# A change to a kernel

A Trainium2 kernel in raw Bass. Each change is traced through the code before it is run; then its result is given, and at the end why.

## The inputs

From the reference program:

~~~python
D_MODEL = 1024
BATCH = 1
SEQ = 512
DEPTH = 1
DEC_BATCH = 8
DEC_SEQ = 8
PAST_LEN = 4096
PAGE_SIZE = 128
D_MIX = D_MODEL
D_ATTN = D_MIX // 2
D_SSM = D_MIX - D_ATTN
HEAD_DIM = 64
N_HEADS = D_ATTN // HEAD_DIM
N_KV_HEADS = N_HEADS
ATTN_SCALE = HEAD_DIM ** -0.5
Q_BLOCK = 128
FORGET_BIAS_INIT = 3.0
SSM_GROUP = 16
N_SSM_GROUPS = D_SSM // SSM_GROUP
SSM_STATE = 64
DT_MIN = 1e-3
DT_MAX = 1e-1
N_EXPERTS = 64
TOP_K = 8
D_EXPERT = 256
D_SHARED = 256
ROUTE_SCALE = 2.5
ROUTER_BIAS_SCALE = 0.01
MOE_BLOCK = 128
RMS_EPS = 1e-6
IN_SPLITS = (D_ATTN, 2 * D_ATTN, 3 * D_ATTN, 3 * D_ATTN + N_HEADS)
D_IN = 3 * D_ATTN + N_HEADS + D_SSM
kernel_name = 'hymba_fox_s5_moe_step'
~~~

The reference program's inputs, by name, type and shape:

~~~text
x_prompt: float32 [1, 512, 1024]
x_sample: float32 [8, 8, 1024]
cache_k: float32 [1, 320, 128, 8, 64]
cache_v: float32 [1, 320, 128, 8, 64]
cache_logf: float32 [1, 320, 128, 8]
page_table: int32 [8, 32]
state_ssm_re: float32 [1, 8, 32, 64]
state_ssm_im: float32 [1, 8, 32, 64]
norm_mix_w: float32 [1, 1024]
w_in: float32 [1, 1024, 2056]
b_forget: float32 [1, 8]
q_norm_w: float32 [1, 64]
k_norm_w: float32 [1, 64]
lambda_re: float32 [1, 32, 64]
lambda_im: float32 [1, 32, 64]
log_dt: float32 [1, 32]
b_re: float32 [1, 32, 64, 16]
b_im: float32 [1, 32, 64, 16]
c_re: float32 [1, 32, 16, 64]
c_im: float32 [1, 32, 16, 64]
d_skip: float32 [1, 512]
w_glu: float32 [1, 512, 512]
b_glu: float32 [1, 512]
attn_out_norm_w: float32 [1, 512]
ssm_out_norm_w: float32 [1, 512]
w_out: float32 [1, 1024, 1024]
norm_ffn_w: float32 [1, 1024]
w_router: float32 [1, 1024, 64]
router_bias: float32 [1, 64]
w_gate_e: float32 [1, 64, 1024, 256]
w_up_e: float32 [1, 64, 1024, 256]
w_down_e: float32 [1, 64, 256, 1024]
w_gate_s: float32 [1, 1024, 256]
w_up_s: float32 [1, 1024, 256]
w_down_s: float32 [1, 256, 1024]
~~~

## The kernel

This version passes the check below. Parts that the changes do not touch are left out, as marked.

~~~python
import concourse.bass as bass
from concourse import mybir
from contextlib import ExitStack
import numpy as np
F32 = mybir.dt.float32
I32 = mybir.dt.int32
BF16 = mybir.dt.bfloat16
ALU = mybir.AluOpType
ACT = mybir.ActivationFunctionType
AX = mybir.AxisListType
P = 128
D = 1024
SEQ = 512
DEC_B, DEC_S = 8, 8
T_S = DEC_B * DEC_S
T = SEQ + T_S
PT = SEQ // P
TT = PT + 1
KD = D // P
DA = 512
HD = 64
NH = 8
HP = NH // 2
# ... lines 24 to 26 left out
GC = 16
NG = DS // GC
NS = 64
PAGE = 128
NPG = 32
N_POOL = 320
NE = 64
TOPK = 8
DE = 256
D_IN = 3 * DA + NH + DS
EPS = 1e-6
MASKED = -1e30
N_PART = 3
L = 8
# ... lines 41 to 44 left out
def rows(t):
    return P if t < PT else T_S
def cols(t):
    return slice(t * P, t * P + rows(t))
# ... lines 49 to 53 left out
    sb = nc.alloc_sbuf_tensor
    m.ident = sb("ident", [P, P], F32)
    m.ones = sb("ones", [P, P], F32)
    m.tri_incl = sb("tri_incl", [P, P], F32)
    m.tri_strict = sb("tri_strict", [P, P], F32)
# ... lines 59 to 78 left out
def project(nc, a, o, m):
    sb, sem = nc.alloc_sbuf_tensor, m.sem
    m.columns = sb("columns", [P, 32], F32)
# ... lines 82 to 85 left out
    m.mixT = sb("mixT", [P, KA + KS, T], F32)
# ... lines 87 to 98 left out
    m.col = dict(norm_mix=NORM_MIX, norm_ffn=NORM_FFN, mix_out=ATTN_OUT, b_glu=B_GLU, d_skip=D_SKIP)
# ... lines 100 to 104 left out
    with (
        nc.sbuf_tensor("x_in", [P, TT, D], F32) as x_in,
        nc.sbuf_tensor("vec_rows", [32, P], F32) as vec_rows,
        nc.sbuf_tensor("w_in", [P, KD, D_IN], F32) as w_in,
        nc.sbuf_tensor("xn", [P, 2, D], F32) as xn,
        nc.sbuf_tensor("xT", [P, KD, T], F32) as xT,
        nc.sbuf_tensor("qkn", [P, 2, 2, DA], F32) as qkn,
        nc.sbuf_tensor("sq", [P, 2 * DA], F32) as sq,
        nc.sbuf_tensor("stat", [P, 3, TT], F32) as stat,
        nc.sbuf_tensor("hstat", [P, 2, 3, 16], F32) as hstat,
        nc.sbuf_tensor("fl", [P, 3, TT * NH], F32) as fl,
        nc.sbuf_tensor("page_col", [P, 2, 1], I32) as page_col,
        nc.sbuf_tensor("seq_after", [P, P], F32) as seq_after,
        nc.sbuf_tensor("after", [P, 2, NH], F32) as after,
        nc.sbuf_tensor("bias_part", [P, N_PART, 2, NH, PAGE], BF16) as bias_part,
        nc.psum_tensor("tr", [P, 2, 512], F32) as tr,
        nc.psum_tensor("pq", [P, 2, 512], F32) as pq,
        nc.psum_tensor("pv", [P, 512], F32) as pv,
        nc.psum_tensor("pf", [P, 512], F32) as pf,
        nc.psum_tensor("pu", [P, 2, 512], F32) as pu,
    ):
# ... lines 126 to 128 left out
        sumsq_done, ms_done, root_done, xn_done = sem("sumsq"), sem("ms"), sem("root"), sem("xn_done")
# ... lines 130 to 132 left out
        sq_done, v_done, f_done, u_done = sem("sq_done"), sem("v_done"), sem("f_done"), sem("u_done")
# ... lines 134 to 143 left out
        with nc.Block(no_gpsimd_drain=True) as block:
            @block.sync
            def _(sp):
# ... lines 147 to 165 left out
                for t in range(TT):
# ... lines 167 to 175 left out
                    if t >= 2:
                        part = t - 2
                        sp.wait_ge(suffix_done, part + 1)
                        for b in range(DEC_B):
                            s, at = b // 4, (b % 4) * NPG
# ... lines 181 to 193 left out
            def _(act):
# ... lines 195 to 236 left out
                for i in range(2 * KS):
                    c, part = i // 2, i % 2
# ... lines 239 to 261 left out
            def _(dve):
# ... lines 263 to 306 left out
                for t in range(TT):
# ... lines 308 to 323 left out
                    inv = hstat[0:n, b, 0, :].rearrange("p (a h) -> p a h", a=2).unsqueeze(3).to_broadcast((n, 2, NH, HD))
# ... lines 325 to 352 left out
            def _(pe):
# ... lines 354 to 384 left out
                for t in range(TT):
# ... lines 386 to 395 left out
                    else:
# ... lines 397 to 404 left out
                        over_width(pv[0:n, :], n, tok, lambda k: w_in[:, k, 2 * DA:3 * DA]).then_inc(v_mm, 1)
# ... lines 406 to 411 left out
                    over_width(pf[0:n, 0:NH], n, tok, lambda k: w_in[:, k, 3 * DA:3 * DA + NH]).then_inc(f_mm, 1)
                    if t >= 1:
                        transposes(t - 1)
                for c in range(KS):
# ... lines 416 to 418 left out
                    over_width(pu[:, 0, :], P, w, lambda k: xT[:, k, 0:SEQ]).then_inc(u_mm, 1)
                    if c >= 1:
                        pe.wait_ge(u_done, 2 * c)
                    over_width(pu[:, 1, 0:T_S], P, w, lambda k: xT[:, k, SEQ:T]).then_inc(u_mm, 1)
                    if c == 0:
                        transposes(TT - 1)
GRP = 4
FOLD = PAGE // (P // GRP)
PAST = NPG * PAGE
GPS = NPG // GRP
N_GRP = DEC_B * GPS
ROWS = P
LAG = 2
RING = 3
ENG = mybir.EngineType
GB = 4
N_GB = NG // GB
def mixers(nc, a, o, m):
    sem = m.sem
    COLS = GRP * PAGE
# ... lines 439 to 447 left out
    def parts_of(u):
        i, r = divmod(u, 2 * PT)
        t, h = divmod(r, 2)
        return i, t, h, (t + 1) * P
    def block_of(turn, phase):
        b, r = divmod(turn - BLOCK_AT - phase, BLOCK_STEP)
        return b if r == 0 and 0 <= b < N_GB else None
# ... lines 455 to 468 stand in the diff
        head_of = sb("head_of", [NH, HP, 4, DEC_S], F32)
        query_of = sb("query_of", [DEC_S, HP, 4, DEC_S], F32)
# ... lines 471 to 477 stand in the diff
        o_rows = sb("o_rows", [ROWS, P], F32)
        g_max = sb("g_max", [ROWS, N_GRP + DEC_B], F32)
        neg_max = sb("neg_max", [ROWS, DEC_B, GPS + 1], F32)
        fade = sb("fade", [ROWS, DEC_B, GPS], F32)
        g_sum = sb("g_sum", [ROWS, DEC_B, GPS], F32)
        row_sum = sb("row_sum", [ROWS, DEC_B, GPS + 2], F32)
# ... lines 484 to 540 left out
        k_in = [sem(f"k_in{i}") for i in range(RING)]
        v_in = [sem(f"v_in{i}") for i in range(RING)]
# ... lines 543 to 547 left out
        kT_mm, kT_act, kT_dve, sc_mm, max_neg, exp_done, fade_done = (
            sem(x) for x in ("kT_mm", "kT_act", "kT_dve", "sc_mm", "max_neg", "exp_done", "fade_done"))
        pT_mm, pT_sb, v_used, out_taken, o_rows_done, oTs_mm, oTs_taken = (
            sem(x) for x in ("pT_mm", "pT_sb", "v_used", "out_taken", "o_rows_done", "oTs_mm", "oTs_taken"))
        s_mm, max_done, probs_done, t_mm, probsT_done = sem("s_mm"), sem("max_done"), sem("probs_done"), sem("t_mm"), sem("probsT_done")
        inv_done, o_mm, o_done, oT_mm, oT_done = sem("inv_done"), sem("o_mm"), sem("o_done"), sem("oT_mm"), sem("oT_done")
# ... lines 554 to 564 left out
        def pages(sp, cache, place, arrived, n):
            ids = nc.values_load_multi_w_load_instructions(m.page_row[0:1, n * GRP:(n + 1) * GRP], engines=(ENG.SP,), min_val=0, max_val=N_POOL - 1,
                                                         skip_runtime_bounds_check_because="a page table holds numbers of pages of the pool")[1]
            for i in range(GRP):
                sp.dma_start(place[:, i * DA:(i + 1) * DA], cache[0, bass.ds(ids[i], 1)].rearrange("n k h d -> (n k) (h d)")).then_inc(arrived, 16)
        with nc.Block(no_gpsimd_drain=True) as block:
            @block.sync
            def _(sp):
                def key_pages(n):
                    if n >= RING:
                        sp.wait_ge(kT_mm, HP * (n - RING + 1))
                    pages(sp, a["cache_k"], k_places[n % RING], k_in[n % RING], n)
                def value_pages(n):
                    if n == RING - 1:
                        sp.wait_ge(nv_mm, 2)
                    if n >= RING:
                        sp.wait_ge(v_used, n - RING + 1)
                    pages(sp, a["cache_v"], v_places[n % RING], v_in[n % RING], n)
                def bias_rows(q):
                    b, at = divmod(2 * q, GPS)
                    if q >= 2:
                        sp.wait_ge(sc_mm, 2 * q - 2)
                    sp.dma_start(bias[:, q % 2, :], m.bias_scr[b].rearrange("a h g k -> (a h) (g k)")[:, at * COLS:(at + 2) * COLS]).then_inc(bias_in[q % 2], 16)
# ... lines 588 to 595 left out
                for i in range(N_GRP):
                    if i + RING < N_GRP:
                        key_pages(i + RING)
                    if i >= LAG and i + RING - LAG < N_GRP:
# ... lines 600 to 605 stand in the diff
                for i, name in enumerate(("ssm_re_sample", "ssm_im_sample")):
                    sp.dma_start(o[name][0].rearrange("(t b) g p -> (b g) t p", t=2), st_out[:, 1:3, i * NS:(i + 1) * NS]).then_inc(fin_out, 16)
                sp.wait_ge(fin_out, 16 * 4)
# ... lines 609 to 717 left out
            def _(act):
# ... lines 719 to 789 left out
                def gate(c):
# ... lines 791 to 862 left out
            def _(dve):
# ... lines 864 to 891 left out
                def sample_placed(b):
                    dve.wait_ge(oTs_mm, b + 1)
                    oT = ps_out[:, 256:256 + ROWS].rearrange("p (a e q) -> p a e q", a=HP, e=4)
                    for e in range(2):
                        rs = slice(e * HD, e * HD + HD)
                        last = dve.tensor_copy(m.mixT[rs, 0:HP, SEQ + b * DEC_S:SEQ + (b + 1) * DEC_S], oT[rs, :, e, :])
                    last.then_inc(oTs_taken, 1)
# ... lines 899 to 1041 left out
                def scanned(b):
                    dve.drain()
                    for g in range(GB):
                        at = b * GB + g
# ... lines 1046 to 1086 left out
                dve.tensor_scalar(neg_max[:, :, 0], g_max[:, N_GRP:N_GRP + DEC_B], -1.0, None, ALU.mult).then_inc(new_max, 1)
# ... lines 1088 to 1098 left out
                for i, bank in ((0, ps_sc), (1, ps_out)):
                    dve.wait_ge(nv_mm, i + 1)
                    dve.tensor_copy(acc[:, 4 * i:4 * i + 4, :].rearrange("p b n -> p (b n)"), bank[:, :]).then_inc(acc_set, 1)
                for turn in range(TURNS):
                    u, n_out = turn, turn - LAG - 1
                    if 0 <= n_out < N_GRP:
                        gathered(n_out)
                        if n_out % GPS == GPS - 1:
                            finished(n_out // GPS)
                    if turn < N_GRP:
                        kT_copy(turn, 1)
                    if 1 <= turn <= N_GRP:
# ... lines 1111 to 1124 stand in the diff
                        steps()
                    if turn == 7:
                        phasors()
# ... lines 1128 to 1156 left out
            def _(pe):
                def k_transposes(n, j):
# ... lines 1159 to 1165 left out
                    last.then_inc(kT_mm, 1)
                def past_scores(n):
# ... lines 1168 to 1179 left out
                    last.then_inc(sc_mm, 1)
# ... lines 1181 to 1187 left out
                def past_values(n):
                    pe.wait_ge(pT_sb, n + 1)
                    pe.wait_ge(v_in[n % RING], 16 * GRP * (n // RING + 1))
                    if n:
                        pe.wait_ge(out_taken, n)
                    if n > GPS:
                        pe.wait_ge(oTs_taken, (n - 1) // GPS)
                    for e in range(FOLD):
                        for j in range(HP):
                            at = e * ROWS + 32 * j
                            last = pe.matmul(ps_out[32 * j:32 * j + 32, 0:P], pT[:, n % 2, at:at + 32], v_places[n % RING][:, e * DA + j * P:e * DA + (j + 1) * P],
                                             start=(e == 0), stop=(e == FOLD - 1), skip_group_check=True, tile_position=(0, 32 * j))
                    last.then_inc(v_used, 1)
                def rows_transposed(b):
                    pe.wait_ge(o_rows_done, b + 1)
                    pe.wait_ge(out_taken, min(GPS * (b + 1) + 1, N_GRP))
                    pe.transpose(ps_out[:, 256:256 + ROWS], o_rows[:, :], m.ident[:, :]).then_inc(oTs_mm, 1)
# ... lines 1205 to 1246 left out
                def e_block(b):
# ... lines 1248 to 1257 left out
                    for t in range(L - 1):
                        at = GC * (L - 1 - t)
# ... lines 1260 to 1323 left out
                pe.transpose(ps_t[0:T_S, 0:ROWS], p_new[:, :, :].rearrange("p b t -> p (b t)"), m.ident[:, :]).then_inc(pTn_mm, 1)
# ... lines 1325 to 1338 left out
                for turn in range(TURNS):
                    u, n_val = turn, turn - LAG
                    if turn < N_GRP:
                        pe.wait_ge(k_in[turn % RING], 16 * GRP * (turn // RING + 1))
                        k_transposes(turn, 0)
                        k_transposes(turn, 1)
                    if 0 <= n_val < N_GRP:
                        past_transposes(n_val)
                    if 1 <= turn <= N_GRP:
                        past_scores(turn - 1)
# ... lines 1349 to 1354 stand in the diff
                        scores(u)
                    if 2 <= u < UNITS + 2:
                        values(u - 2)
                    if block_of(turn, 5) is not None:
                        y_block(block_of(turn, 5))
                    if block_of(turn, 1) is not None:
                        e_block(block_of(turn, 1))
                    if block_of(turn, 0) is not None:
# ... lines 1363 to 1372 stand in the diff
                        pe.wait_ge(glu_loaded, 16)
                        pe.wait_ge(z_done, KS)
                        pe.wait_ge(fin_sb, 1)
                        for c in range(KS):
                            for k in range(KS):
                                last = pe.matmul(ps_c[:, c * T_S:(c + 1) * T_S], w_glu[:, k, c * P:(c + 1) * P], z[:, k, SEQ:T], start=(k == 0), stop=(k == KS - 1))
# ... lines 1379 to 1384 left out
BLK = 32
QUAD = P // BLK
PAIRED, TRIPLE = 4, 8
MAX_BLK = QUAD * (T * TOPK // P + NE) + 2 * PAIRED + 3 * TRIPLE + QUAD
TAB = 4 * P
# ... lines 1390 to 1392 left out
RING_W = 4
def registers(nc, engine, table, at, n, low, high):
    return nc.values_load_multi_w_load_instructions(table[0:1, bass.ds(at, n)], engines=(engine,), min_val=low, max_val=high)[1]
def load_gate_up(sp, a, m, e, s):
    for i, name in enumerate(("w_gate_e", "w_up_e")):
        sp.dma_start(m.w_gu[:, s, i, :, :], a[name][0, bass.ds(e, 1)].rearrange("e (p k) n -> p (e k) n", k=KD)).then_inc(m.w_in[s], 16)
def load_down(sp, a, m, e, s):
    sp.dma_start(m.w_dn[:, s, :, :], a["w_down_e"][0, bass.ds(e, 1)].rearrange("e (p j) n -> p (e j) n", j=2)).then_inc(m.w_in[s], 16)
def mix_and_route(nc, a, o, m):
    sem = m.sem
    m.h_dram = nc.dram_tensor("h_dram", (T, D), F32, kind="Internal").ap()
    m.parts = nc.dram_tensor("parts_dram", (T * TOPK, D), F32, kind="Internal").ap()
    psb = nc.alloc_sbuf_tensor
    m.xres = psb("xres", [P, TT, D], F32)
    m.pos = psb("pos", [P, TT, NE], F32)
    m.pick = psb("pick", [P, TT, NE, N_COL], mybir.dt.bfloat16)
    m.exp_tab = psb("exp_tab", [1, TAB], I32)
    m.use_tab = psb("use_tab", [1, TAB // QUAD, 2], I32)
# ... lines 1411 to 1423 stand in the diff
        h_row, xn = m.w_dn[:, 0], m.w_dn[:, 1]
        st = sb("st_f", [P, 3, TT], F32)
        score = sb("score", [P, TT, NE], F32)
        biased = sb("biased", [P, TT, NE], F32)
        top = sb("top", [P, TT, 8], F32)
        mask = sb("mask", [P, TT, NE], F32)
        gate = sb("gate", [P, TT, NE], F32)
        rest = sb("rest", [P, TT, NE], F32)
        part = sb("part", [P, TT, NE], F32)
        gsum = sb("gsum", [P, 2, TT], F32)
        v_rest = m.v[:, :, :].rearrange("p t n -> p (t n)")[:, 2 * T:2 * T + 2 * TT * NE].rearrange("p (a t e) -> p a t e", a=2, e=NE)
        ranked, fresh = v_rest[:, 0], v_rest[:, 1]
        tok_i = sb("tok_r", [P, 3, TT], I32)
        tok_f = sb("tok_rf", [P, 4, TT], F32)
# ... lines 1438 to 1446 left out
        found = m.ssm_rows[:, n_hits:n_hits + (2 * TAB // P + 2) * NE].rearrange("p (i e) -> p i e", e=NE)
        entry = sb("entry", [P, 2 * TAB // P + 2], F32)
        free_i = sb("free_i", [1, NE], I32)
        order_i = sb("order_i", [1, TAB // QUAD], I32)
        ps = scope.enter_context(nc.psum_tensor("ps_e8", [P, 8, 512], F32))
# ... lines 1452 to 1460 stand in the diff
        r_mm, score_done, mask_done, rank_mm, cum_done, exp_mm = (
            sem(x) for x in ("r_mm", "score_done", "mask_done", "rank_mm", "cum_done", "exp_mm"))
        gu_mm, silu_done, act_done, dn_mm, acc_done = (sem(x) for x in ("gus_mm", "silu_s", "act_s", "dns_mm", "acc_done"))
        iota_done, tables_done, x_again = sem("iota_done"), sem("tables_done"), sem("x_again")
        with nc.Block(no_gpsimd_drain=True) as block:
            @block.sync
            def _(sp):
# ... lines 1468 to 1483 stand in the diff
                sp.wait_ge(tables_done, 1)
                first = registers(nc, mybir.EngineType.SP, m.load_tab, 0, RING_W, 0, NE - 1)
                for s in range(RING_W - 1):
# ... lines 1487 to 1489 left out
                sp.wait_ge(gu_mm, 2)
# ... lines 1491 to 1494 left out
            def _(pool):
# ... lines 1496 to 1498 left out
                pool.iota(blk_no[:, :], [[P, TAB // P]], base=0, channel_multiplier=1, allow_small_or_imprecise_dtypes=True)
                pool.iota(exp_row[:, :], [[1, NE]], base=0, channel_multiplier=0, allow_small_or_imprecise_dtypes=True)
                pool.drain()
                pool.memset(fresh[:, :, 0:1], 0.0)
                pool.drain()
# ... lines 1504 to 1516 stand in the diff
                    if t + 1 < TT:
                        act.wait_ge(h_done, t)
# ... lines 1519 to 1521 left out
                act.wait_ge(r_mm, TT)
                act.activation(score[:, 0:PT, :].rearrange("p t e -> p (t e)"), ps[:, 7, 0:PT * NE], ACT.Sigmoid)
                act.activation(score[0:T_S, PT, :], ps[0:T_S, 7, PT * NE:TT * NE], ACT.Sigmoid).then_inc(score_done, 1)
                for f in range(2):
                    act.wait_ge(gu_mm, f + 1)
                    b = 4 * f
                    act.activation(actT[:, f, 0:SEQ], ps[:, b, :], ACT.Silu)
                    act.activation(actT[:, f, SEQ:T], ps[:, b + 1, 0:T_S], ACT.Silu).then_inc(silu_done, 1)
# ... lines 1530 to 1553 stand in the diff
                    dve.reciprocal(st[0:n, 0, t:t + 1], st[0:n, 2, t:t + 1])
                    if t >= 2:
                        dve.wait_ge(tr_mm, 2 * (t - 1))
                    dve.drain()
                    dve.tensor_scalar(xn[0:n, t % 2, :], m.xres[0:n, t, :], st[0:n, 0, t:t + 1], None, ALU.mult).then_inc(xn2, 1)
                    dve.drain()
                    tt(h_row[0:n, t % 2, :], xn[0:n, t % 2, :], ffn_row[0:n, :], ALU.mult).then_inc(h_done, 1)
                    for half in range(2):
                        dve.wait_ge(tr_mm, 2 * t + half + 1)
                        c = m.col["norm_ffn"] + 4 * half
                        w = m.columns[:, c:c + 4].unsqueeze(2).to_broadcast((P, 4, n))
                        tt(hT[:, 4 * half:4 * half + 4, cols(t)], ps[:, half, :].rearrange("p (k n) -> p k n", n=P)[:, :, 0:n], w, ALU.mult).then_inc(hT_done, 1)
                over_experts = lambda x: x.unsqueeze(2).to_broadcast((P, TT, NE))
# ... lines 1567 to 1587 left out
                tt(mask[:, :, :], rest[:, :, :], biased[:, :, :], ALU.is_lt).then_inc(mask_done, 1)
                dve.drain()
                tt(gate[:, :, :], score[:, :, :], mask[:, :, :], ALU.mult)
                dve.tensor_tensor_scan(ranked[:, :, :].rearrange("p t e -> p (t e)"), fresh[:, :, :].rearrange("p t e -> p (t e)"),
# ... lines 1592 to 1616 stand in the diff
                N2, N3, W2, W3, B3, B4, O3, O4 = (n_f[:, i:i + 1] for i in range(8))
                run = lambda out, x: dve.tensor_tensor_scan(out, m.ones[:, 0:NE], x, 0.0, ALU.mult, ALU.add)
                dve.wait_ge(rank_mm, 1)
                dve.tensor_copy(count, ps[:, 3, TT * NE:(TT + 1) * NE])
                ts(cnt_i[:, 0, :], ps[:, 3, TT * NE:(TT + 1) * NE], float(P - 1), None, ALU.add)
# ... lines 1622 to 1695 left out
                dve.tensor_reduce(entry[:, :], found[:, :, :], AX.X, ALU.add).then_inc(cum_done, 1)
# ... lines 1697 to 1705 left out
                ts(loop_f[:, 4:5], loop_f[:, 3:4], float(2 * QUAD - 1), n_f[0:1, 5:6], ALU.add, ALU.add)
                dve.drain()
                dve.tensor_copy(m.loop_tab[:, 2:3], loop_f[:, 4:5])
                dve.drain()
                ts(m.loop_tab[:, 3:4], m.loop_tab[:, 2:3], QUAD.bit_length(), None, ALU.arith_shift_right)
                dve.wait_ge(exp_mm, 1)
                lanes = ps[0:1, 3, 0:TAB].rearrange("o (s j) -> o s j", j=QUAD)[:, :, QUAD - 1]
                dve.tensor_copy(m.load_tab[:, :], ps[0:1, 1, 0:NE])
                ts(free_i[:, :], ps[0:1, 1, P:P + NE], float(QUAD - 1), None, ALU.add)
                dve.tensor_copy(order_i[:, :], lanes)
                dve.tensor_copy(m.exp_tab[:, :], ps[0:1, 7, 0:TAB])
                dve.drain()
                dve.sem_inc(tables_done, 1)
# ... lines 1719 to 1724 stand in the diff
                dve.drain()
                for t in range(TT):
                    n = rows(t)
                    dve.wait_ge(dn_mm, t + 1)
# ... lines 1729 to 1743 stand in the diff
                    for half in range(2):
                        if t >= 1:
                            pe.wait_ge(hT_done, 2 * (t - 1) + half + 1)
                        for j in range(4):
# ... lines 1748 to 1798 stand in the diff
                    n = rows(t)
                    if t >= 2:
                        pe.wait_ge(acc_done, t - 1)
                    for half in range(2):
# ... lines 1803 to 1806 left out
def experts(nc, a, o, m):
    sem = m.sem
# ... lines 1809 to 1812 left out
    with ExitStack() as scope:
        sb = lambda *args: scope.enter_context(nc.sbuf_tensor(*args))
        w_gu, w_dn, w_in = m.w_gu, m.w_dn, m.w_in
# ... lines 1816 to 1830 left out
        gate = sb("gate_e", [P, 2], F32)
# ... lines 1832 to 1841 left out
        gu_mm, silu_done, a_done, aT_mm, aT_done = (sem(x) for x in ("gu_mm", "silu_e", "a_done", "aT_mm", "aT_done"))
        dn_mm, y_act, y_dve, gate_done = (sem(x) for x in ("dn_mm_e", "y_act", "y_dve", "gate_e"))
        part_in = [sem(f"part_in{c}") for c in range(RING_W + RING_W // 2)]
# ... lines 1845 to 1847 left out
        with nc.Block(no_gpsimd_drain=True) as block:
            @block.sync
            def _(sp):
# ... lines 1851 to 1854 left out
                for e in range(RING_W, NE):
# ... lines 1856 to 1859 left out
                    sp.wait_ge(gu_mm, free[s])
# ... lines 1861 to 1866 left out
                sp.wait_ge(w_in[RING_W - 1], 48 * (NE // RING_W))
# ... lines 1868 to 1948 left out
            def _(dve):
# ... lines 1950 to 1952 left out
                def select(n):
# ... lines 1954 to 1956 left out
                    for j in range(QUAD):
                        at = slice(j * BLK, (j + 1) * BLK)
# ... lines 1959 to 2007 left out
            def _(pe):
                n_two, n_three = registers(nc, ENG.PE, m.loop_tab, 0, 2, 1, MAX_LOOPS)
                n_loops = loops(ENG.PE)
                def find(n):
# ... lines 2012 to 2015 left out
                    for t in range(TT):
                        for j in range(QUAD):
                            at = slice(j * BLK, (j + 1) * BLK)
# ... lines 2019 to 2073 left out
                with pe.Fori(n_three, n_loops) as i:
                    for u in range(2):
                        step = i * 2 + u
                        needed, at = registers(nc, ENG.PE, use_tab, step * 2, 2, 0, NE)
                        needed = nc.s_assert_within(needed, 1, NE)
                        at = nc.s_assert_within(at, 0, RING_W - 1)
# ... lines 2080 to 2095 left out
    def sem(name):
        m.sems.append(nc.alloc_semaphore(name))
        return m.sems[-1]
    m.sem = sem
# ... lines 2100 to 2123 left out
~~~

## The check

Each version is built for the chip and then run in the instruction-level simulator with its race detector on. The run must end, and the outputs must be finite and agree with the reference within bounds. A version can fail by a data race, a semaphore race, a deadlock, NaN or inf, wrong values, a read of memory that it has not written, or a refusal by the build. The simulator fills memory that was never written with NaN and refuses most reads of bytes that still belong to an earlier tile.

## Change 1, to the kernel above

~~~diff
--- before.py
+++ after.py
@@ -455,14 +455,19 @@
     def skip_of(turn):
         k, r = divmod(turn - SKIP_AT + 2 * BLOCK_STEP * (KS - 1), 2 * BLOCK_STEP)
         return k if r == 0 and 0 <= k < KS else None
+    PLACE, KT = FOLD * DA, 2 * HP * COLS
+    ring = nc.alloc_sbuf_tensor("ring", [P, 2 * RING * PLACE + KT], F32)
+    m.w_gu = ring[:, :].rearrange("p (s g k n) -> p s g k n", g=2, k=KD, n=DE)
+    m.w_out = ring[:, 0:KD * D].rearrange("p (k n) -> p k n", k=KD)
+    m.w_gu_s = m.w_gu[:, RING_W - 1].rearrange("p g k n -> p (g k n)").rearrange("p (k n) -> p k n", k=KD)
+    m.w_out_in, m.ws_in = nc.alloc_semaphore("w_out_in"), nc.alloc_semaphore("ws_in")
     with ExitStack() as scope:
         sb = lambda *args: scope.enter_context(nc.sbuf_tensor(*args))
         ps = lambda *args: scope.enter_context(nc.psum_tensor(*args))
         flat = lambda x: x[:, :, :].rearrange("p a n -> p (a n)")
-        k_ring = sb("k_ring", [P, RING, FOLD * DA], F32)
-        v_ring = sb("v_ring", [P, RING, FOLD * DA], F32)
-        k_places = [k_ring[:, i, :] for i in range(RING)]
-        v_places = [v_ring[:, i, :] for i in range(RING)]
+        k_places = [ring[:, i * PLACE:(i + 1) * PLACE] for i in range(RING)]
+        kT_grp = ring[:, RING * PLACE:RING * PLACE + KT].rearrange("p (i j n) -> p i j n", i=2, j=HP)
+        v_places = [ring[:, (RING + i) * PLACE + KT:(RING + i + 1) * PLACE + KT] for i in range(RING)]
         bias = sb("bias", [N_PART * NH, 2, 2 * COLS], BF16)
         part_rows = sb("part_rows", [N_PART * NH, HP, 4, DEC_S], F32)
         part_of = sb("part_of", [N_PART * NH, HP, 4, DEC_S], BF16)
@@ -471,7 +476,6 @@
         neg_cn = sb("neg_cn", [T_S, NH], F32)
         neg_cnT = sb("neg_cnT", [NH, T_S], F32)
         q_rows = sb("q_rows", [P, DEC_B, HP, 4, DEC_S], F32)
-        kT_grp = sb("kT_grp", [P, 2, HP, COLS], F32)
         p_grp = sb("p_grp", [ROWS, 2, COLS], F32)
         pT = sb("pT", [P, 2, FOLD * ROWS], F32)
         acc = sb("acc", [ROWS, DEC_B, P], F32)
@@ -600,6 +604,12 @@
                         value_pages(i + RING - LAG)
                     if i >= 2 and i % 2 == 0 and i + 2 < N_GRP:
                         bias_rows(i // 2 + 1)
+                sp.wait_ge(kT_mm, HP * N_GRP)
+                sp.wait_ge(sc_mm, N_GRP)
+                sp.dma_start(m.w_out, a["w_out"][0].rearrange("(k p) n -> p k n", p=P)).then_inc(m.w_out_in, 16)
+                sp.wait_ge(v_used, N_GRP - 1)
+                for i, name in enumerate(("w_gate_s", "w_up_s")):
+                    sp.dma_start(m.w_gu_s[:, :, i * DE:(i + 1) * DE], a[name][0].rearrange("(k p) n -> p k n", p=P)).then_inc(m.ws_in, 16)
                 sp.wait_ge(fin_sb, 1)
                 sp.dma_start(o["ssm_re_prompt"][0, 0], st_out[0:NG, 0, 0:NS]).then_inc(fin_out, 16)
                 sp.dma_start(o["ssm_im_prompt"][0, 0], st_out[0:NG, 0, NS:P]).then_inc(fin_out, 16)
@@ -1111,14 +1121,14 @@
                         past_maximum(turn - 1)
                     if turn < N_GRP:
                         kT_copy(turn, 3)
+                    if n_out >= GPS and n_out % GPS == 0:
+                        sample_placed(n_out // GPS - 1)
                     if turn >= 4 and turn % 2 == 0 and turn // 2 - 2 < UNITS // 2:
                         placed(turn // 2 - 2)
                     if u < UNITS:
                         maximum(u)
                     if 1 <= u <= UNITS:
                         inverse(u - 1)
-                    if n_out >= GPS and n_out % GPS == 0:
-                        sample_placed(n_out // GPS - 1)
                     if 1 <= u <= UNITS:
                         transposed(u - 1)
                     if turn == 4:
@@ -1349,6 +1359,10 @@
                     if turn < N_GRP:
                         k_transposes(turn, 2)
                         k_transposes(turn, 3)
+                    if n_val > GPS and (n_val - 1) % GPS == 0:
+                        rows_transposed((n_val - 1) // GPS - 1)
+                    if 0 <= n_val < N_GRP:
+                        past_values(n_val)
                     if turn >= 4 and turn % 2 == 0 and turn // 2 - 2 < UNITS // 2:
                         out_transpose(turn // 2 - 2)
                     if u < UNITS:
@@ -1363,10 +1377,6 @@
                         w_block(block_of(turn, 0))
                     if 1 <= u <= UNITS:
                         p_transposes(u - 1)
-                    if n_val > GPS and (n_val - 1) % GPS == 0:
-                        rows_transposed((n_val - 1) // GPS - 1)
-                    if 0 <= n_val < N_GRP:
-                        past_values(n_val)
                     if turn == SKIP_AT - 2:
                         last_states()
                     if turn == SKIP_AT + 1:
@@ -1411,13 +1421,11 @@
     m.load_tab = psb("load_tab", [1, NE], I32)
     m.free_tab = psb("free_tab", [1, NE], I32)
     m.loop_tab = psb("loop_tab", [1, 4], I32)
-    m.w_gu = psb("w_gu", [P, RING_W, 2, KD, DE], F32)
     m.w_dn = psb("w_dn", [P, RING_W, 2, D], F32)
     m.w_in = [nc.alloc_semaphore(f"w_in_e{s}") for s in range(RING_W)]
     with ExitStack() as scope:
         sb = lambda *args: scope.enter_context(nc.sbuf_tensor(*args))
-        w_out = m.w_gu[:, 0:2].rearrange("p s g k n -> p (s g k n)").rearrange("p (k n) -> p k n", k=8)
-        w_gu_s = m.w_gu[:, 3].rearrange("p g k n -> p (g k n)").rearrange("p (k n) -> p k n", k=KD)
+        w_out, w_gu_s = m.w_out, m.w_gu_s
         w_dn_s = m.w_dn[:, 3]
         w_router = sb("w_router", [P, KD, NE], F32)
         ffn_row = m.w_dn[:, 2, 0, :]
@@ -1452,9 +1460,9 @@
         sq = (m.kT, m.qT)
         hT = m.mixT
         actT = m.uT
-        inv = m.v[:, :, :].rearrange("p t n -> p (t n)")[:, 0:2 * T].rearrange("p (a n) -> p a n", a=2)
-        w_in_e, ws_in, misc_in = sem("w_out_in"), sem("ws_in"), sem("misc_in")
-        sq_done, ms_mm, ms_done, root_done, mix_done = (sem(x) for x in ("sqe", "ms_mm", "mse", "roote", "mix_done"))
+        inv = sb("inv_mix", [P, 3, 2 * TT], F32)
+        ws_dn_in, misc_in = sem("ws_dn_in"), sem("misc_in")
+        sq_done, added, ms_mm, ms_done, root_done, mix_done = (sem(x) for x in ("sqe", "sq_added", "ms_mm", "mse", "roote", "mix_done"))
         o_mm, x1_done, ss_done, ms2, root2, xn2, tr_mm, hT_done, h_done = (
             sem(x) for x in ("oe_mm", "x1_done", "ss_e", "ms2", "root2", "xn2", "tr_e", "hT_done", "h_done"))
         h_out = [sem("h_out0"), sem("h_out1")]
@@ -1468,16 +1476,13 @@
                 for t in range(TT):
                     rows_in = a["x_prompt"][0, t * P:(t + 1) * P, :] if t < PT else a["x_sample"].rearrange("b s d -> (b s) d")
                     sp.dma_start(m.xres[0:rows(t), t, :], rows_in).then_inc(x_again, 16)
-                sp.dma_start(w_out[:, :, :], a["w_out"][0].rearrange("(k p) n -> p k n", p=P)).then_inc(w_in_e, 16)
+                sp.dma_start(ffn_row[:, :], a["norm_ffn_w"][0].partition_broadcast(P)).then_inc(misc_in, 16)
                 sp.dma_start(w_router[:, :, :], a["w_router"][0].rearrange("(k p) n -> p k n", p=P)).then_inc(misc_in, 16)
-                sp.dma_start(w_gu_s[:, :, 0:DE], a["w_gate_s"][0].rearrange("(k p) n -> p k n", p=P)).then_inc(ws_in, 16)
-                sp.dma_start(w_gu_s[:, :, DE:2 * DE], a["w_up_s"][0].rearrange("(k p) n -> p k n", p=P)).then_inc(ws_in, 16)
-                sp.dma_start(w_dn_s[:, :, :], a["w_down_s"][0].rearrange("(k p) n -> p k n", p=P)).then_inc(ws_in, 16)
-                sp.dma_start(ffn_row[:, :], a["norm_ffn_w"][0].partition_broadcast(P)).then_inc(misc_in, 16)
+                sp.dma_start(w_dn_s[:, :, :], a["w_down_s"][0].rearrange("(k p) n -> p k n", p=P)).then_inc(ws_dn_in, 16)
                 for t in range(TT):
                     sp.wait_ge(h_done, t + 1)
                     sp.dma_start(m.h_dram[t * P:t * P + rows(t), :], h_row[0:rows(t), t % 2, :]).then_inc(h_out[t % 2], 16)
-                sp.wait_ge(o_mm, TT)
+                sp.wait_ge(o_mm, 2 * TT)
                 sp.wait_ge(tr_mm, 2 * TT)
                 sp.wait_ge(h_out[0], 16 * 3)
                 sp.wait_ge(h_out[1], 16 * 2)
@@ -1504,13 +1509,14 @@
                 pool.sem_inc(iota_done, 1)
             @block.scalar
             def _(act):
-                for i in range(2):
-                    act.activation(sq[i][:, :, :], m.mixT[:, 4 * i:4 * i + 4, :], ACT.Square).then_inc(sq_done, 1)
+                for k in range(8):
+                    act.activation(sq[k // 4][:, k % 4, :], m.mixT[:, k, :], ACT.Square).then_inc(sq_done, 1)
                 act.wait_ge(ms_done, 1)
-                act.activation(inv, inv, ACT.Sqrt).then_inc(root_done, 1)
+                act.activation(inv[:, 1, 0:2 * PT], inv[:, 0, 0:2 * PT], ACT.Sqrt)
+                act.activation(inv[0:T_S, 1, 2 * PT:], inv[0:T_S, 0, 2 * PT:], ACT.Sqrt).then_inc(root_done, 1)
                 for t in range(TT):
                     n = rows(t)
-                    act.wait_ge(x1_done, t + 1)
+                    act.wait_ge(x1_done, 2 * t + 2)
                     act.activation(h_row[0:n, t % 2, :], m.xres[0:n, t, :], ACT.Square, accum_out=st[0:n, 0, t:t + 1]).then_inc(ss_done, 1)
                     act.wait_ge(ms2, t + 1)
                     act.activation(st[0:n, 2, t:t + 1], st[0:n, 1, t:t + 1], ACT.Sqrt).then_inc(root2, 1)
@@ -1530,24 +1536,31 @@
             @block.vector
             def _(dve):
                 tt = dve.tensor_tensor
+                for i in range(2):
+                    for k in range(4 * i, 4 * i + 4):
+                        c = m.col["mix_out"] + k
+                        dve.wait_ge(sq_done, k + 1)
+                        dve.tensor_scalar(m.mixT[:, k, :], m.mixT[:, k, :], m.columns[:, c:c + 1], None, ALU.mult).then_inc(mix_done, 1)
+                    tt(sq[i][:, 0:2, :], sq[i][:, 0:2, :], sq[i][:, 2:4, :], ALU.add)
+                    dve.drain()
+                    tt(sq[i][:, 0, :], sq[i][:, 0, :], sq[i][:, 1, :], ALU.add).then_inc(added, 1)
                 dve.wait_ge(ms_mm, 1)
-                for i in range(2):
-                    dve.tensor_scalar(inv[:, i, 0:SEQ], ps[:, i, :], 1.0 / DA, EPS, ALU.mult, ALU.add)
-                    last = dve.tensor_scalar(inv[:, i, SEQ:T], ps[:, 2, i * T_S:(i + 1) * T_S], 1.0 / DA, EPS, ALU.mult, ALU.add)
-                last.then_inc(ms_done, 1)
+                dve.tensor_scalar(inv[:, 0, 0:2 * PT], ps[:, 6, 0:2 * PT], 1.0 / DA, EPS, ALU.mult, ALU.add)
+                dve.tensor_scalar(inv[0:T_S, 0, 2 * PT:], ps[0:T_S, 6, 2 * PT:2 * TT], 1.0 / DA, EPS, ALU.mult, ALU.add).then_inc(ms_done, 1)
                 dve.wait_ge(root_done, 1)
-                dve.reciprocal(inv, inv)
-                dve.drain()
-                for k in range(8):
-                    c = m.col["mix_out"] + k
-                    dve.scalar_tensor_tensor(m.mixT[:, k, :], m.mixT[:, k, :], m.columns[:, c:c + 1], inv[:, k // 4, :],
-                                             ALU.mult, ALU.mult).then_inc(mix_done, 1)
+                dve.reciprocal(inv[:, 2, 0:2 * PT], inv[:, 1, 0:2 * PT])
+                dve.reciprocal(inv[0:T_S, 2, 2 * PT:], inv[0:T_S, 1, 2 * PT:])
                 dve.wait_ge(misc_in, 32)
                 dve.wait_ge(x_again, 16 * TT)
                 for t in range(TT):
                     n = rows(t)
-                    dve.wait_ge(o_mm, t + 1)
-                    tt(m.xres[0:n, t, :], m.xres[0:n, t, :], ps[0:n, 3 + 2 * (t % 2):5 + 2 * (t % 2), :].rearrange("p a n -> p (a n)"), ALU.add).then_inc(x1_done, 1)
+                    for half in range(2):
+                        x1 = m.xres[0:n, t, half * 512:(half + 1) * 512]
+                        dve.wait_ge(o_mm, 2 * t + half + 1)
+                        for i in range(2):
+                            dve.drain()
+                            last = dve.scalar_tensor_tensor(x1, ps[0:n, 2 + 2 * half + i, :], inv[0:n, 2, 2 * t + i:2 * t + i + 1], x1, ALU.mult, ALU.add)
+                        last.then_inc(x1_done, 1)
                     dve.wait_ge(ss_done, t + 1)
                     dve.tensor_scalar(st[0:n, 1, t:t + 1], st[0:n, 0, t:t + 1], 1.0 / D, EPS, ALU.mult, ALU.add).then_inc(ms2, 1)
                     dve.wait_ge(root2, t + 1)
@@ -1592,25 +1605,6 @@
                                        mask[:, :, :].rearrange("p t e -> p (t e)"), 0.0, ALU.mult, ALU.add)
                 dve.drain()
                 dve.tensor_reduce(gsum[:, 0, :], gate[:, :, :], AX.X, ALU.add)
-                tt(m.pick[:, :, :, 3], over_experts(tok_f[:, 3, :]), ranked[:, :, :], ALU.subtract)
-                dve.drain()
-                dve.reciprocal(gsum[:, 1, :], gsum[:, 0, :])
-                dve.tensor_scalar(gate[:, :, :], gate[:, :, :], 2.5, None, ALU.mult)
-                dve.drain()
-                tt(gate[:, :, :], gate[:, :, :], over_experts(gsum[:, 1, :]), ALU.mult)
-                dve.drain()
-                dve.tensor_copy(m.pick[:, :, :, 4], gate[:, :, :])
-                dve.drain()
-                tt(rest[:, :, :], gate[:, :, :], m.pick[:, :, :, 4], ALU.subtract)
-                dve.drain()
-                dve.tensor_copy(m.pick[:, :, :, 5], rest[:, :, :])
-                dve.drain()
-                tt(part[:, :, :], rest[:, :, :], m.pick[:, :, :, 5], ALU.subtract)
-                dve.drain()
-                dve.tensor_copy(m.pick[:, :, :, 6], part[:, :, :])
-                dve.wait_ge(silu_done, 1)
-                tt(actT[:, 0, 0:SEQ], actT[:, 0, 0:SEQ], ps[:, 2, :], ALU.mult)
-                tt(actT[:, 0, SEQ:T], actT[:, 0, SEQ:T], ps[:, 1, 64:64 + T_S], ALU.mult).then_inc(act_done, 1)
                 (count, n_big, in2, r2, of2, in3, r3, of3, of4, r4, b4, end, order, first, tmp, tmp2) = (cnt[:, i, :] for i in range(16))
                 stt = dve.scalar_tensor_tensor
                 ts = dve.tensor_scalar
@@ -1719,6 +1713,25 @@
                 ts(m.free_tab[:, :], free_i[:, :], QUAD.bit_length() - 1, None, ALU.arith_shift_right)
                 ts(m.use_tab[:, :, 0], order_i[:, :], 1.0, None, ALU.add)
                 ts(m.use_tab[:, :, 1], order_i[:, :], RING_W - 1, None, ALU.bitwise_and)
+                tt(m.pick[:, :, :, 3], over_experts(tok_f[:, 3, :]), ranked[:, :, :], ALU.subtract)
+                dve.drain()
+                dve.reciprocal(gsum[:, 1, :], gsum[:, 0, :])
+                dve.tensor_scalar(gate[:, :, :], gate[:, :, :], 2.5, None, ALU.mult)
+                dve.drain()
+                tt(gate[:, :, :], gate[:, :, :], over_experts(gsum[:, 1, :]), ALU.mult)
+                dve.drain()
+                dve.tensor_copy(m.pick[:, :, :, 4], gate[:, :, :])
+                dve.drain()
+                tt(rest[:, :, :], gate[:, :, :], m.pick[:, :, :, 4], ALU.subtract)
+                dve.drain()
+                dve.tensor_copy(m.pick[:, :, :, 5], rest[:, :, :])
+                dve.drain()
+                tt(part[:, :, :], rest[:, :, :], m.pick[:, :, :, 5], ALU.subtract)
+                dve.drain()
+                dve.tensor_copy(m.pick[:, :, :, 6], part[:, :, :])
+                dve.wait_ge(silu_done, 1)
+                tt(actT[:, 0, 0:SEQ], actT[:, 0, 0:SEQ], ps[:, 2, :], ALU.mult)
+                tt(actT[:, 0, SEQ:T], actT[:, 0, SEQ:T], ps[:, 1, 64:64 + T_S], ALU.mult).then_inc(act_done, 1)
                 dve.wait_ge(silu_done, 2)
                 tt(actT[:, 1, 0:SEQ], actT[:, 1, 0:SEQ], ps[:, 6, :], ALU.mult)
                 tt(actT[:, 1, SEQ:T], actT[:, 1, SEQ:T], ps[:, 5, 64:64 + T_S], ALU.mult).then_inc(act_done, 1)
@@ -1729,15 +1742,6 @@
                     tt(m.xres[0:n, t, :], m.xres[0:n, t, :], ps[0:n, 2 * (t % 2):2 * (t % 2) + 2, :].rearrange("p a n -> p (a n)"), ALU.add).then_inc(acc_done, 1)
             @block.tensor
             def _(pe):
-                for i in range(2):
-                    pe.wait_ge(sq_done, i + 1)
-                    for k in range(4):
-                        pe.matmul(ps[:, i, :], m.ones[:, :], sq[i][:, k, 0:SEQ], start=(k == 0), stop=(k == 3))
-                    for k in range(4):
-                        last = pe.matmul(ps[:, 2, i * T_S:(i + 1) * T_S], m.ones[:, :], sq[i][:, k, SEQ:T], start=(k == 0), stop=(k == 3))
-                last.then_inc(ms_mm, 1)
-                pe.wait_ge(w_in_e, 16)
-                pe.wait_ge(ms_done, 1)
                 def transposes(t):
                     n = rows(t)
                     pe.wait_ge(xn2, t + 1)
@@ -1748,51 +1752,77 @@
                             k = 4 * half + j
                             last = pe.transpose(ps[:, half, j * P:j * P + n], xn[0:n, t % 2, k * P:(k + 1) * P], m.ident[0:n, 0:n])
                         last.then_inc(tr_mm, 1)
-                pe.wait_ge(mix_done, 8)
+                def mean_squares():
+                    pe.wait_ge(added, 2)
+                    for t in range(TT):
+                        for i in range(2):
+                            last = pe.matmul(ps[0:rows(t), 6, 2 * t + i:2 * t + i + 1], sq[i][:, 0, cols(t)], m.ones[:, 0:1], start=True, stop=True)
+                    last.then_inc(ms_mm, 1)
+                def router(t):
+                    pe.wait_ge(hT_done, 2 * t + 2)
+                    for k in range(KD):
+                        last = pe.matmul(ps[0:rows(t), 7, t * NE:(t + 1) * NE], hT[:, k, cols(t)], w_router[:, k, :], start=(k == 0), stop=(k == KD - 1))
+                    last.then_inc(r_mm, 1)
+                def ranks():
+                    pe.wait_ge(mask_done, 1)
+                    for t in range(TT + 1):
+                        tiles = range(min(t + 1, TT))
+                        for s in tiles:
+                            last = pe.matmul(ps[:, 3, t * NE:(t + 1) * NE], (m.tri_strict if s == t else m.ones)[0:rows(s), :], mask[0:rows(s), s, :],
+                                             start=(s == 0), stop=(s == tiles[-1]))
+                    last.then_inc(rank_mm, 1)
+                def entries():
+                    pe.wait_ge(cum_done, 1)
+                    for c in range(2 * TAB // P + 2):
+                        bank, at = ((7, c), (3, c - TAB // P), (6, c - 2 * TAB // P))[c // (TAB // P)]
+                        last = pe.matmul(ps[0:1, bank, at * P:(at + 1) * P], entry[:, c:c + 1], m.ident[:, :], start=True, stop=True)
+                    last.then_inc(exp_mm, 1)
+                def shared(f, i, ks, part):
+                    for k in ks:
+                        w = w_gu_s[:, k, i * DE + f * P:i * DE + (f + 1) * P]
+                        if part == 0:
+                            last = pe.matmul(ps[:, 4 * f + 2 * i, :], w, hT[:, k, 0:SEQ], start=(k == 0), stop=(k == KD - 1))
+                        else:
+                            last = pe.matmul(ps[:, 4 * f + 1, i * 64:i * 64 + T_S], w, hT[:, k, SEQ:T], start=(k == 0), stop=(k == KD - 1))
+                    return last
+                pe.wait_ge(m.w_out_in, 16)
                 for t in range(TT):
                     n = rows(t)
-                    if t >= 2:
-                        pe.wait_ge(x1_done, t - 1)
                     for half in range(2):
-                        for k in range(8):
-                            last = pe.matmul(ps[0:n, 3 + 2 * (t % 2) + half, :], m.mixT[:, k, cols(t)], w_out[:, k, half * 512:(half + 1) * 512],
-                                             start=(k == 0), stop=(k == 7))
-                    last.then_inc(o_mm, 1)
+                        if t >= 1:
+                            pe.wait_ge(x1_done, 2 * (t - 1) + half + 1)
+                        for i in range(2):
+                            for k in range(4 * i, 4 * i + 4):
+                                if t == 0 and half == 0:
+                                    pe.wait_ge(mix_done, k + 1)
+                                last = pe.matmul(ps[0:n, 2 + 2 * half + i, :], m.mixT[:, k, cols(t)], w_out[:, k, half * 512:(half + 1) * 512],
+                                                 start=(k % 4 == 0), stop=(k % 4 == 3))
+                        last.then_inc(o_mm, 1)
+                        if t == 0 and half == 0:
+                            mean_squares()
                     if t >= 1:
                         transposes(t - 1)
+                    if t == 1:
+                        pe.wait_ge(misc_in, 32)
+                    if t >= 2:
+                        router(t - 2)
                 transposes(TT - 1)
-                pe.wait_ge(misc_in, 32)
-                pe.wait_ge(hT_done, 2 * TT)
-                for t in range(TT):
-                    n = rows(t)
-                    for k in range(KD):
-                        last = pe.matmul(ps[0:n, 7, t * NE:(t + 1) * NE], hT[:, k, cols(t)], w_router[:, k, :], start=(k == 0), stop=(k == KD - 1))
-                    last.then_inc(r_mm, 1)
-                pe.wait_ge(ws_in, 48)
-                for f in range(2):
-                    if f == 1:
-                        pe.wait_ge(mask_done, 1)
-                        for t in range(TT + 1):
-                            tiles = range(min(t + 1, TT))
-                            for s in tiles:
-                                last = pe.matmul(ps[:, 3, t * NE:(t + 1) * NE], (m.tri_strict if s == t else m.ones)[0:rows(s), :], mask[0:rows(s), s, :],
-                                                 start=(s == 0), stop=(s == tiles[-1]))
-                        last.then_inc(rank_mm, 1)
-                    for i, bank in ((0, 4 * f), (1, 4 * f + 2)):
-                        for k in range(KD):
-                            w = w_gu_s[:, k, i * DE + f * P:i * DE + (f + 1) * P]
-                            pe.matmul(ps[:, bank, :], w, hT[:, k, 0:SEQ], start=(k == 0), stop=(k == KD - 1))
-                        for k in range(KD):
-                            w = w_gu_s[:, k, i * DE + f * P:i * DE + (f + 1) * P]
-                            last = pe.matmul(ps[:, 4 * f + 1, i * 64:i * 64 + T_S], w, hT[:, k, SEQ:T], start=(k == 0), stop=(k == KD - 1))
-                        if f == 1 and i == 0:
-                            pe.wait_ge(act_done, 1)
-                            pe.wait_ge(cum_done, 1)
-                            for c in range(2 * TAB // P + 2):
-                                bank, at = ((7, c), (3, c - TAB // P), (1, c - 2 * TAB // P))[c // (TAB // P)]
-                                final = pe.matmul(ps[0:1, bank, at * P:(at + 1) * P], entry[:, c:c + 1], m.ident[:, :], start=True, stop=True)
-                            final.then_inc(exp_mm, 1)
-                    last.then_inc(gu_mm, 1)
+                router(TT - 2)
+                router(TT - 1)
+                pe.wait_ge(m.ws_in, 32)
+                shared(0, 0, range(0, KD // 2), 0)
+                ranks()
+                shared(0, 0, range(KD // 2, KD), 0)
+                shared(0, 0, range(KD), 1)
+                shared(0, 1, range(KD), 0)
+                shared(0, 1, range(KD), 1).then_inc(gu_mm, 1)
+                entries()
+                shared(1, 0, range(KD), 0)
+                shared(1, 0, range(KD), 1)
+                pe.wait_ge(tables_done, 1)
+                shared(1, 1, range(KD), 0)
+                shared(1, 1, range(KD), 1).then_inc(gu_mm, 1)
+                pe.wait_ge(ws_dn_in, 16)
                 pe.wait_ge(act_done, 2)
                 pe.wait_ge(tables_done, 1)
                 for t in range(TT):
~~~

### Trace

1. The hunks, in order.
 - Mixers: one persistent `ring`; `m.w_gu`, `m.w_out`, `m.w_gu_s`, `k_places`, `kT_grp` and `v_places` become views of it. `m.w_out_in` and `m.ws_in` are new. The old `kT_grp` goes.
 - SP prefetches `w_out`, `w_gate_s` and `w_up_s` at the end of mixers.
 - DVE `sample_placed`, PE `rows_transposed` and `past_values` move earlier in a turn.
 - `mix_and_route`: `w_gu` is no longer allocated; `inv` is a new small tile; semaphores are renamed and `added` is new.
 - SP drops three loads; the waits change to `o_mm >= 2*TT`.
 - ACT does eight squares and column-form roots.
 - DVE scales `mixT` first, adds squares, and applies `inv` at the residual add.
 - DVE: the pick block and first shared product move after the tables.
 - PE is rewritten as `mean_squares`, `router`, `ranks`, `entries` and `shared`, in banks 0 to 7.

2. Ring sizes. FOLD = 128/32 = 4, `PLACE` = 2048, COLS = 512, `KT` = 4096. The total is 6*2048 + 4096 = 16384 floats, equal to 4*2*8*256 for `m.w_gu`. Keys are 0..6143, kT 6144..10239, values 10240..16383. The old tiles summed to the same 64 KiB, so growth is only `inv`, 120 bytes a partition.

3. Does the `w_out` prefetch overwrite live data? It covers 0..8191: three key places and kT slot 0. SP waits `kT_mm >= HP * N_GRP` = 256 (four increments for each of 64 groups) and `sc_mm >= 64`, the last score read of kT. Closed by these two waits.

4. Does the `w_gu_s` prefetch overwrite a value place? It covers 12288..16383, which is places 1 and 2. The last users are groups 61 (61%3 = 1) and 62 (62%3 = 2). `v_used >= 63` means groups 0..62 are finished; group 63 uses place 0 at 10240..12287, outside the write. Closed.

5. Can the moved PE work hang? Take turn 11: n_val = 9, n_out = 8. PE `rows_transposed(0)` waits `out_taken >= 9`; DVE does `gathered(8)` first in turn 11, from `past_values(8)` of turn 10. `past_values(9)` waits `oTs_taken >= 1`; DVE `sample_placed(0)` now follows `kT_copy(turn, 3)` and needs only `oTs_mm`. At the end, turn 67 has n_val = 65 and the minimum gives 64. This cycle does not close. Where ACT raises `pT_sb` is in left-out lines.

6. Mixing. ACT squares k, then `sq_done` reaches k+1; DVE waits k+1 before scaling `mixT[:, k, :]`, so the read precedes the overwrite. The adds follow k = 3 or 7, with a drain between, and `added` reaches 2. PE waits `added >= 2`, and writes columns 0..9 of bank 6. For t = 4 only 64 partitions are written, and `inv[0:T_S, ..]` reads only those. `dve.drain()` separates the reciprocals from their use as scalars.

7. Output banks. Half 0 uses banks 2 and 3, half 1 uses 4 and 5. PE at t = 1, half 0 waits `x1_done >= 1`; at t = 4, half 1 it waits 8. DVE raises 2t+half+1 after its second add, and waits `o_mm` with the same number. SP's final wait of 10 matches ten increments. `hT` overwrites `mixT[:, :, cols(t)]` only after `tr_mm`, which PE issues behind the output matmuls of tile t+1. Each `scalar_tensor_tensor` has one PSUM tensor, which the Trainium skill's PSUM page allows. Sound.

8. Router and shared. `router` runs for t = 0..4 in bank 7, each after `hT_done >= 2t+2`; `misc_in >= 32` counts the two remaining loads. `shared(0, 0, ..)` starts bank 0 after `hT_done >= 10`, so the transpose readers are finished. `ranks()` splits that accumulation but writes bank 3, so bank 0's bits stay. `m.ws_in >= 32` counts two loads, `ws_dn_in` one.

9. `entries()`. The bank choice is now `((7, c), (3, c - TAB // P), (6, c - 2 * TAB // P))`. With TAB = 512, c = 0..3 goes to bank 7, 4..7 to bank 3, and 8, 9 to bank 6, columns 0..127 and 128..255. Before, c = 8 and 9 went to bank 1.

10. Who reads c = 8 and 9? After `dve.wait_ge(exp_mm, 1)`, lines outside every hunk read `dve.tensor_copy(m.load_tab[:, :], ps[0:1, 1, 0:NE])` and `ts(free_i[:, :], ps[0:1, 1, P:P + NE], ...)`. These still name bank 1. The other two readers name 3 and 7, and match. Could something else place the tables in bank 1? PE writes it in `transposes` (half 1) and in `shared(0, i, .., 1)`, nowhere else in this stage.

11. What bank 1 holds then. Columns 0..63 hold the shared gate projection of 64 sample tokens in partition 0; columns 128..191 hold the transposed normalized rows of tile 4. Both are finite signed values, not expert numbers. `load_tab` becomes small integers, some very probably negative; `free_tab` becomes about 0 or 1.

12. Consequence. After `tables_done`, SP does `registers(..., m.load_tab, 0, RING_W, 0, NE - 1)`, which declares 0..63 and passes no skip of the runtime bounds check, unlike `pages`. A negative entry violates it, or indexes `a["w_gate_e"]` before its start. If the first four happen to be in range, `experts` goes on to entries 4..63, where negatives are almost sure. Should none be refused, wrong experts are loaded, and early `free[s]` releases permit overwriting of weights in use.

13. A side question: do ACT and DVE meet in bank 1? ACT's Silu of `ps[:, b + 1, 0:T_S]` has no order with DVE's bank 1 read, since `silu_done` is now waited later. The PSUM page counts reads against reads as a collision, so an overlap is possible, though the `cum_done` path probably comes later.

14. The moved pick block uses `gate`, `rest`, `part` and `ranked`; whether the left-out middle reuses them is not shown. `act_done >= 2` still covers both products.

15. Forecast. The prefetch and mixing reorder hold. The certain fault is the bank move in `entries()` with its two readers left at bank 1: expert indices are garbage on every schedule. The first symptom is most likely an expert index outside 0..63, refused as out of bounds; wrong values, or a race, rank next.

Verdict before the run: it reads memory that it has not written, or goes out of bounds (chance of passing: 4 in 100).

### Result

The version failed with a data race.

~~~text
PsumBankConflict: PSUM bank conflict (core 0): DVE READ(ps_e8) and the earlier Activation READ(ps_e8) both use PSUM bank 1, partitions 0-31, and nothing orders them: the earlier instruction is Activation instruction #602 and engine DVE is only synchronized with Activation instructions through #600.
Prior Instruction I-12815 : ACT Activation out=[dt.float32@uT_set+512:[[2304, 128], [1, 64]]] in=[dt.float32@ps_e8_set+512:[[4096, 128], [1, 64]], 0, 1, 0] func=ActivationFunctionType.Silu  update:S[silu_s]++1
Current Instruction I-13095 : DVE TensorCopy wait:S[exp_mm]>=1 out=[dt.int32@load_tab_set:[[64, 1], [1, 64]]] in=[dt.float32@ps_e8_set+512:[[4096, 1], [1, 64]]] 
~~~

## Trying a fix

Steps 10 and 13 found it: I-13095, the `load_tab` copy after `exp_mm`, reads bank 1 beside I-12815, ACT's Silu #602, while DVE is synchronized only through #600. Both readers of entries 8 and 9 must name bank 6.

~~~diff
--- before.py
+++ after.py
@@ -1705,6 +1705,6 @@
                 dve.wait_ge(exp_mm, 1)
                 lanes = ps[0:1, 3, 0:TAB].rearrange("o (s j) -> o s j", j=QUAD)[:, :, QUAD - 1]
-                dve.tensor_copy(m.load_tab[:, :], ps[0:1, 1, 0:NE])
-                ts(free_i[:, :], ps[0:1, 1, P:P + NE], float(QUAD - 1), None, ALU.add)
+                dve.tensor_copy(m.load_tab[:, :], ps[0:1, 6, 0:NE])
+                ts(free_i[:, :], ps[0:1, 6, P:P + NE], float(QUAD - 1), None, ALU.add)
                 dve.tensor_copy(order_i[:, :], lanes)
                 dve.tensor_copy(m.exp_tab[:, :], ps[0:1, 7, 0:TAB])
~~~

Bank 6 is where `entries()` puts both rows, at columns 0 and 128. PE next writes it in `shared(1, 1, ..)`, behind `tables_done`, and ACT's first Silu pair uses only banks 0 and 1. The patch adds no wait and no space. The remaining risk is a second fault hidden so far: the pick block now runs after left-out lines that might reuse `gate`, `rest` or `ranked`. That seems unlikely. Chance of passing: 88 in 100.

The patched version passed the check.

The pass confirms that with both readers on bank 6 no other fault shows, so the hidden fault feared for the moved pick block did not appear; the patched version was not run on a chip. The patch cures the fault, adds no wait and gives up no part of the change. Returning `entries()` to bank 1 would also need an order behind the first Silus and the first shared product.

## Why change 1 failed

The deciding rule, from the message and the Trainium skill's PSUM page, is that unordered accesses by two engines to one bank and quadrant conflict, reads included.

Before the change, DVE waited `silu_done` ≥ 1 for its first shared product, ahead of the tables, and PE waited `act_done` ≥ 1 before the entry matmuls. The change moved the first below the tables and dropped the second.

A chip would be harmed: without the repair the tables hold projection and transpose data on every schedule. A collision would also need overlap in time (not run).

The trace in hindsight. Step 13 named the pair that the message reports, but the forecast failed in weighing it. The step set it aside with "the `cum_done` path probably comes later", assuming that timing matters. The checker asks for an order: no wait in the printed lines leads from the Silu's `silu_done` to the `load_tab` copy, and the message shows that the left-out DVE lines hold none either.

Step 15 put the index refusal first. The printed order shows otherwise: the bank 1 read comes before `sem_inc(tables_done, 1)`, and SP's `registers` follows that wait, so the conflict is met earlier.

Of the waits on `act_done`, step 14 looked only at the one for 2, and it never listed the deleted `pe.wait_ge(act_done, 1)`.

Step 10's "nowhere else in this stage" is false. DVE's last adds read `ps[0:n, 2 * (t % 2):2 * (t % 2) + 2, :]` after `dn_mm`, so the down projection also fills bank 1 for even t. PE reaches it only after `tables_done`, so the step's conclusion about the tables stands.

The wrong table values of steps 11 and 12 are real by the code, but no run showed them. The patched version lacks both faults, since it reads bank 6.

To carry over. When a matmul's output moves to another PSUM bank, check that every reader moved with it. When a wait is moved or deleted, check which accesses of two engines to one PSUM bank and quadrant it kept in order, reads against reads included, by following semaphores and not by expected timing.
